# Splitting the low-part work of the last expert item's final weight unit between VectorE and GpSimd, with the semaphores that publish it

A Trainium2 kernel in raw Bass, reviewed for correctness before it was run.

## The reference

~~~python
import jax, jax.numpy as jnp
from jax import lax
import numpy as np
D_MODEL = 1024
BATCH = 1
SEQ = 256
DEPTH = 2
CHUNK = 64
EPS = 1e-6
HG_HEADS = 4
HG_DK = 128
HG_DV = 128
HG_WIDTH = HG_HEADS * HG_DV
SW_HEADS = 8
KV_HEADS = 2
GROUP = SW_HEADS // KV_HEADS
HEAD_DIM = 64
SW_WIDTH = SW_HEADS * HEAD_DIM
KV_WIDTH = KV_HEADS * HEAD_DIM
WINDOW = 128
W_CHUNKS = WINDOW // CHUNK
IN_WIDTH = 4 * HG_WIDTH + SW_WIDTH + 2 * KV_WIDTH + 2 * D_MODEL
D_FF = 3584
N_EXPERTS = 8
TOP_K = 2
N_DENSE = (DEPTH + 1) // 2
N_MOE = DEPTH // 2
PLE_DIM = 256
kernel_name = "hybrid_hgrn2_swa_moe_trunk"
def rms_norm(x, gain):
    xf = x.astype(jnp.float32)
    y = xf * lax.rsqrt(jnp.mean(xf * xf, axis=-1, keepdims=True) + EPS)
    return (y * gain.astype(jnp.float32)).astype(x.dtype)
def swiglu(h, wg, wu, wd):
    return (jax.nn.silu(h @ wg) * (h @ wu)) @ wd
def hgrn2_mixer(q, f_logit, inp, g, lb, norm_gain):
    B, S, _ = q.shape
    nc = S // CHUNK
    f = lb + (1.0 - lb) * jax.nn.sigmoid(f_logit.astype(jnp.float32))
    logf = jnp.log(f)
    k = 1.0 - f
    qf = jax.nn.silu(q.astype(jnp.float32))
    def to_chunks(t, d):
        return t.reshape(B, nc, CHUNK, HG_HEADS, d).transpose(1, 0, 3, 2, 4)
    tri = jnp.tril(jnp.ones((CHUNK, CHUNK), dtype=bool))
    def step(state, xs):
        qc, kc, ic, lfc = xs
        b = jnp.cumsum(lfc, axis=2)
        b_last = b[:, :, -1:, :]
        o_inter = jnp.einsum('bhtk,bhkv->bhtv', qc * jnp.exp(b), state)
        diff = b[:, :, :, None, :] - b[:, :, None, :, :]
        decay = jnp.exp(jnp.where(tri[:, :, None], diff, -jnp.inf))
        scores = jnp.einsum('bhtk,bhsk,bhtsk->bhts', qc, kc, decay)
        o_intra = jnp.einsum('bhts,bhsv->bhtv', scores, ic)
        new_state = (jnp.exp(b_last[:, :, 0, :])[..., None] * state
                     + jnp.einsum('bhsk,bhsv->bhkv', kc * jnp.exp(b_last - b), ic))
        return new_state, o_inter + o_intra
    init = jnp.zeros((B, HG_HEADS, HG_DK, HG_DV), jnp.float32)
    _, o = lax.scan(step, init, (to_chunks(qf, HG_DK), to_chunks(k, HG_DK),
                                 to_chunks(inp.astype(jnp.float32), HG_DV),
                                 to_chunks(logf, HG_DK)))
    o = o.transpose(1, 0, 3, 2, 4).reshape(B, S, HG_HEADS, HG_DV)
    o = rms_norm(o, norm_gain.reshape(HG_HEADS, HG_DV)).reshape(B, S, HG_WIDTH)
    return (o * jax.nn.silu(g.astype(jnp.float32))).astype(q.dtype)
def swa_mixer(q, k, v, q_gain, k_gain, sinks):
    B, S, _ = q.shape
    nc = S // CHUNK
    scale = HEAD_DIM ** -0.5
    q = rms_norm(q.reshape(B, S, SW_HEADS, HEAD_DIM), q_gain).astype(jnp.float32) * scale
    k = rms_norm(k.reshape(B, S, KV_HEADS, HEAD_DIM), k_gain).astype(jnp.float32)
    v = v.reshape(B, S, KV_HEADS, HEAD_DIM).astype(jnp.float32)
    pad = (W_CHUNKS - 1) * CHUNK
    def band(t):
        tp = jnp.pad(t, ((0, 0), (pad, 0), (0, 0), (0, 0)))
        tp = tp.reshape(B, nc + W_CHUNKS - 1, CHUNK, KV_HEADS, HEAD_DIM)
        return jnp.concatenate([tp[:, j:j + nc] for j in range(W_CHUNKS)], axis=2)
    qb = q.reshape(B, nc, CHUNK, KV_HEADS, GROUP, HEAD_DIM)
    kb, vb = band(k), band(v)
    s = jnp.einsum('bnqhgd,bnkhd->bnhgqk', qb, kb)
    key_chunk = (jnp.arange(nc)[:, None]
                 + (jnp.arange(W_CHUNKS * CHUNK) // CHUNK)[None, :] - (W_CHUNKS - 1))
    valid = key_chunk >= 0
    s = jnp.where(valid[None, :, None, None, None, :], s, -jnp.inf)
    sink = jnp.broadcast_to(
        sinks.astype(jnp.float32).reshape(KV_HEADS, GROUP)[None, None, :, :, None, None],
        s.shape[:-1] + (1,))
    probs = jax.nn.softmax(jnp.concatenate([s, sink], axis=-1), axis=-1)[..., :-1]
    o = jnp.einsum('bnhgqk,bnkhd->bnqhgd', probs, vb)
    return o.reshape(B, S, SW_WIDTH).astype(q.dtype)
def moe_swiglu(h, w_router, wg, wu, wd):
    B, S, D = h.shape
    t = h.reshape(B * S, D)
    logits = (t @ w_router).astype(jnp.float32)
    top_vals, top_idx = lax.top_k(logits, TOP_K)
    w = jax.nn.softmax(top_vals, axis=-1)
    gates = jnp.sum(jax.nn.one_hot(top_idx, N_EXPERTS, dtype=jnp.float32) * w[..., None], axis=1)
    def expert(acc, xs):
        g_e, wg_e, wu_e, wd_e = xs
        return acc + g_e[:, None].astype(t.dtype) * swiglu(t, wg_e, wu_e, wd_e), None
    acc, _ = lax.scan(expert, jnp.zeros_like(t), (gates.T, wg, wu, wd))
    return acc.reshape(B, S, D)
def setup_inputs(seed: int = 0) -> dict:
    key = jax.random.key(seed)
    ks = jax.random.split(key, 24)
    f32 = jnp.float32
    def nrm(k, shape, fan_in):
        return jax.random.normal(k, shape, f32) * fan_in ** -0.5
    def gain(k, shape):
        return 1.0 + 0.02 * jax.random.normal(k, shape, f32)
    return {
        "x": jax.random.normal(ks[0], (BATCH, SEQ, D_MODEL), f32),
        "p": jax.random.normal(ks[1], (DEPTH, BATCH, SEQ, PLE_DIM), f32),
        "lb_logits": jax.random.normal(ks[2], (DEPTH, HG_WIDTH), f32),
        "g_mix": gain(ks[3], (DEPTH, D_MODEL)),
        "w_in": nrm(ks[4], (DEPTH, D_MODEL, IN_WIDTH), D_MODEL),
        "q_norm": gain(ks[5], (DEPTH, HEAD_DIM)),
        "k_norm": gain(ks[6], (DEPTH, HEAD_DIM)),
        "sinks": 0.5 * jax.random.normal(ks[7], (DEPTH, SW_HEADS), f32),
        "hgrn_norm": gain(ks[8], (DEPTH, HG_WIDTH)),
        "w_pa": nrm(ks[9], (DEPTH, HG_WIDTH, D_MODEL), HG_WIDTH),
        "w_pb": nrm(ks[10], (DEPTH, SW_WIDTH, D_MODEL), SW_WIDTH),
        "w_o": nrm(ks[11], (DEPTH, D_MODEL, D_MODEL), D_MODEL),
        "g_ffn": gain(ks[12], (DEPTH, D_MODEL)),
        "w_dense_gate": nrm(ks[13], (N_DENSE, D_MODEL, D_FF), D_MODEL),
        "w_dense_up": nrm(ks[14], (N_DENSE, D_MODEL, D_FF), D_MODEL),
        "w_dense_down": nrm(ks[15], (N_DENSE, D_FF, D_MODEL), D_FF),
        "w_router": nrm(ks[16], (N_MOE, D_MODEL, N_EXPERTS), D_MODEL),
        "w_moe_gate": nrm(ks[17], (N_MOE, N_EXPERTS, D_MODEL, D_FF), D_MODEL),
        "w_moe_up": nrm(ks[18], (N_MOE, N_EXPERTS, D_MODEL, D_FF), D_MODEL),
        "w_moe_down": nrm(ks[19], (N_MOE, N_EXPERTS, D_FF, D_MODEL), D_FF),
        "g_ple": gain(ks[20], (DEPTH, D_MODEL)),
        "w_ple_gate": nrm(ks[21], (DEPTH, D_MODEL, D_MODEL), D_MODEL),
        "w_ple_up": nrm(ks[22], (DEPTH, PLE_DIM, D_MODEL), PLE_DIM),
    }
def reference(x, p, lb_logits, g_mix, w_in, q_norm, k_norm, sinks, hgrn_norm,
              w_pa, w_pb, w_o, g_ffn, w_dense_gate, w_dense_up, w_dense_down,
              w_router, w_moe_gate, w_moe_up, w_moe_down, g_ple, w_ple_gate, w_ple_up):
    lb_soft = jax.nn.softmax(lb_logits.astype(jnp.float32), axis=0)
    lb_all = jnp.cumsum(lb_soft, axis=0) - lb_soft[0]
    sizes = [HG_WIDTH] * 4 + [SW_WIDTH, KV_WIDTH, KV_WIDTH, D_MODEL, D_MODEL]
    split_points = np.cumsum(sizes)[:-1].tolist()
    for i in range(DEPTH):
        h = rms_norm(x, g_mix[i])
        proj = h @ w_in[i]
        qa, fa, ia, ga, qb, kb, vb, gate_a, gate_b = jnp.split(proj, split_points, axis=-1)
        ya = hgrn2_mixer(qa, fa, ia, ga, lb_all[i], hgrn_norm[i])
        yb = swa_mixer(qb, kb, vb, q_norm[i], k_norm[i], sinks[i])
        merged = (jax.nn.sigmoid(gate_a) * (ya @ w_pa[i])
                  + jax.nn.sigmoid(gate_b) * (yb @ w_pb[i]))
        x = x + merged @ w_o[i]
        h2 = rms_norm(x, g_ffn[i])
        if i % 2 == 0:
            j = i // 2
            x = x + swiglu(h2, w_dense_gate[j], w_dense_up[j], w_dense_down[j])
        else:
            j = i // 2
            x = x + moe_swiglu(h2, w_router[j], w_moe_gate[j], w_moe_up[j], w_moe_down[j])
        gate_p = jax.nn.sigmoid(rms_norm(x, g_ple[i]) @ w_ple_gate[i])
        x = x + gate_p * (p[i].astype(x.dtype) @ w_ple_up[i])
    return x
_drawn_inputs = setup_inputs
def setup_inputs(seed=0):
    import zlib
    import numpy as np
    out = dict(_drawn_inputs(seed))
    spreads = {}
    factors = {'q_norm': 6.389, 'k_norm': 3.697, 'sinks': 8.0, 'g_ple': 8.0}
    for name, (base, spread) in spreads.items():
        noise = np.random.default_rng([zlib.crc32(name.encode()), seed]).standard_normal(out[name].shape)
        drawn = base * np.exp(spread * noise) if base else spread * noise
        out[name] = __import__('jax').numpy.asarray(drawn.astype(out[name].dtype))
    for name, factor in factors.items():
        out[name] = (out[name] * factor).astype(out[name].dtype)
    return out
~~~

## The kernel before

This version passed the check below.

Parts that the change does not touch are left out, as marked.

~~~python
from contextlib import ExitStack
import concourse.bass as bass
from concourse import mybir
ALU = mybir.AluOpType
ACT = mybir.ActivationFunctionType
F32 = mybir.dt.float32
F32R = mybir.dt.float32r
I32 = mybir.dt.int32
U8 = mybir.dt.uint8
AX_X = mybir.AxisListType.X
P = 128
BANK = 512
EPS = 1e-6
CHUNK = 64
BLOCK = 32
HEADS = 4
SW_HEADS = 8
KV_HEADS = 2
HEAD_DIM = 64
TOP_K = 2
RAW_SLOTS = 6
SLOTS = 3
ROWS = 88
UNIT = 2048
WAKE = 9
MASKED = -1e30
F_LEAST = 1e-19
def build_trunk(nc, x_in, p_in, lb_logits, g_mix, w_in, q_norm, k_norm, sinks, hgrn_norm, w_pa, w_pb, w_o,
                g_ffn, w_dense_gate, w_dense_up, w_dense_down, w_router, w_moe_gate, w_moe_up, w_moe_down,
                g_ple, w_ple_gate, w_ple_up, out):
    _, SEQ, D = x_in.shape
    DEPTH = p_in.shape[0]
    PLE = p_in.shape[3]
    IN = w_in.shape[2]
    D_FF = w_dense_gate.shape[2]
    EXPERTS = w_moe_gate.shape[1]
    TILES = SEQ // P
    KD = D // P
    HW = HEADS * P
    SW = SW_HEADS * HEAD_DIM
    KV = KV_HEADS * HEAD_DIM
    STEPS = D_FF // BANK
    EXTRA = 5
    ITEMS = EXPERTS + EXTRA + 1
# ... lines 45 to 49 left out
    F, Q, G, QA, KVA, I, GATES = range(7)
    IN_COLUMNS = [(HW, BANK), (0, BANK), (3 * HW, BANK), (4 * HW, BANK), (4 * HW + SW, 2 * KV), (2 * HW, BANK)]
    COLUMN_BANK = [4, 2, 0, 2, 0, 2, 0, 0, 0, 0]
    IN_COLUMNS += [(4 * HW + SW + 2 * KV + c * BANK, BANK) for c in range(2 * D // BANK)]
    OUTS = len(IN_COLUMNS) * TILES
    PER_STEP = 2 * KD * BANK // UNIT + BANK // P * D // UNIT
    G_UNITS = KD * BANK // UNIT
    D_UNITS = BANK // P * D // UNIT
    PER_ITEM = STEPS * PER_STEP
# ... lines 59 to 68 left out
    MIX_UNITS = [in_units(i) + wide_units(w_pa[i]) + wide_units(w_pb[i]) + wide_units(w_o[i]) for i in range(DEPTH)]
    PLE_UNITS = [wide_units(w_ple_gate[i]) + wide_units(w_ple_up[i]) for i in range(DEPTH)]
    IN_UNITS = len(in_units(0))
    COLUMN_UNIT = [sum(KD * width // UNIT for _, width in IN_COLUMNS[:c]) for c in range(len(IN_COLUMNS) + 1)]
    GATE_UNITS = D * D // P // UNIT
    PA_AT, PB_AT = IN_UNITS, IN_UNITS + 2
    WO_AT = IN_UNITS + 4
# ... lines 76 to 88 left out
    DENSE_UNITS = mixer_units(w_dense_gate[0], w_dense_up[0], w_dense_down[0])
# ... lines 90 to 94 left out
    MOE = UP1 + 1
    MIX_AT = [MIX0, MIX1]
    END = MOE + GATE_UNITS
    LEVEL_HALF = [64, 32, 16, 8, 4, 2, 1, 128]
    LEVEL_COUNT = len(LEVEL_HALF)
    FIRST_PARTS = [(0, 0, 1), (0, 1, 1), (0, 2, 1), (0, 3, 1), (1, 0, 2), (1, 2, 2)]
    FIRST_ENDS = [(0, 3), (1, 2)]
    FIRST_COUNT = {(0, 0): 1, (0, 1): 2, (0, 2): 3, (1, 0): 4}
    TASKS = 2
    PIECES = [(0, 0), (1, 0), (0, 1), (1, 1)]
    WO0_OUT, DENSE_OUT, PLE0_OUT, WO1_OUT, PLE1_OUT = range(5)
    STAGE_OF_NORM = [None, WO0_OUT, DENSE_OUT, PLE0_OUT, WO1_OUT]
    P_BANK = [4, 7]
    OUT_BANK = 5
    NORM_BANK = [0, 0, 4]
# ... lines 110 to 115 left out
    with ExitStack() as ctx:
        def sb(name, shape, dt=F32):
            return ctx.enter_context(nc.sbuf_tensor(name, shape, dt))
        def sem(name):
            return ctx.enter_context(nc.semaphore(name))
# ... lines 121 to 166 left out
        LEVELS = [16, 8, 4, 2, 1]
# ... lines 168 to 183 left out
        BLOCKS = [slice(b * BLOCK, (b + 1) * BLOCK) for b in range(P // BLOCK)]
        CHUNKS = [slice(c * CHUNK, (c + 1) * CHUNK) for c in range(P // CHUNK)]
# ... lines 186 to 232 left out
        ps = ctx.enter_context(nc.psum_tensor("ps", [P, 8, BANK], F32))
        x_rows = nc.dram_tensor("x_rows", [SEQ + P, D], F32)
        x_sum = nc.dram_tensor("x_sum", [SEQ + P, D], F32)
        slot_rows = nc.dram_tensor("slot_rows", [P * ITEMS, 2], F32)
        GATE, UP, TRA, TRB = 4, 5, 6, 7
# ... lines 238 to 328 left out
        mergedT_high = sem("mergedT_high")
        mergedT_ready = sem("mergedT_ready")
        x_updated = sem("x_updated")
        silu_done = sem("silu_done")
        act_ready = sem("act_ready")
        act_transposed = sem("act_transposed")
        actT_high = sem("actT_high")
        actT_ready = sem("actT_ready")
        logits_done = sem("logits_done")
        logits_copied = sem("logits_copied")
        logits_turned = sem("logits_turned")
        top_ready = sem("top_ready")
        route_exps = sem("route_exps")
        chosen_ready = sem("chosen_ready")
        places_done = sem("places_done")
        routed = sem("routed")
        picks_ready = sem("picks_ready")
        gathered = sem("gathered")
        gatheredT_high = sem("gatheredT_high")
        gatheredT_ready = sem("gatheredT_ready")
        spread_ready = sem("spread_ready")
        slot_next_ready = sem("slot_next_ready")
        item_silu = sem("item_silu")
        item_act = sem("item_act")
        item_act_transposed = sem("item_act_transposed")
        item_actT_high = sem("item_actT_high")
        item_actT = sem("item_actT")
        item_y_done = sem("item_y_done")
        item_y_ready = sem("item_y_ready")
        last_y_high = sem("last_y_high")
        last_y_low = sem("last_y_low")
        end_unit_high = sem("end_unit_high")
        end_unit_low = sem("end_unit_low")
        sums_stored = sem("sums_stored")
        sum_token_ready = sem("sum_token_ready")
        x_summed = sem("x_summed")
        item_combined = sem("item_combined")
        item_added = sem("item_added")
        p_transposed = sem("p_transposed")
        pT_high = sem("pT_high")
        pT_ready = sem("pT_ready")
        ple_gate_ready = sem("ple_gate_ready")
        ple_up_tile0 = sem("ple_up_tile0")
        ple_up_taken = sem("ple_up_taken")
        stored = sem("stored")
        MIX_GAIN, FFN_GAIN, PLE_GAIN = 0, DEPTH * KD, 2 * DEPTH * KD
        HGRN_GAIN = 3 * DEPTH * KD
        LB_AT = HGRN_GAIN + DEPTH * HEADS
        Q_GAIN = LB_AT + DEPTH * HEADS
        K_GAIN = Q_GAIN + DEPTH
        PARAM_ROWS = K_GAIN + DEPTH
        PARAM_DMAS = 2 + 2 + 2
        MIX_ROWS = DEPTH * KD
        block = ctx.enter_context(nc.Block())
        @block.sync
        def _(sp):
            def load_unit(n, source, items=0):
                if n >= RAW_SLOTS:
                    sp.wait_ge(low_ready, n - RAW_SLOTS + 1 + items * PER_ITEM)
                k = source.shape[1]
                dst = raw[:, n % RAW_SLOTS, :].rearrange("p (k n) -> p k n", k=k)
                sp.dma_start(dst, source).then_inc(raw_filled[n % RAW_SLOTS], 16)
            for k in range(UNIT // BANK):
                cols = slice(k * SEQ, (k + 1) * SEQ)
                sp.dma_start(x[:, :, cols], x_in[0].rearrange("(t p) d -> p t d", p=P)[:, :, cols]).then_inc(x_loaded[k], 16)
                if k:
                    sp.dma_start(raw[:, 0, k * BANK:(k + 1) * BANK], MIX_UNITS[0][0][:, k, :]).then_inc(
                        raw_filled[0] if k == UNIT // BANK - 1 else first_filled[k], 16)
            load_unit(1, MIX_UNITS[0][1])
# ... lines 398 to 430 left out
            for piece, (t, half) in enumerate(PIECES):
                cols = slice(half * BANK, (half + 1) * BANK)
                sp.wait_ge(x_updated, 4 * PLE1_OUT + piece + 1)
                sp.dma_start(out[0, t * P:(t + 1) * P, cols], x[:, t, cols]).then_inc(stored, 16)
            sp.wait_ge(stored, 16 * len(PIECES))
        @block.gpsimd
        def _(pool):
            steps = [0]
            def link(ins):
                steps[0] += 1
                ins.then_inc(pool_step, 1)
                pool.wait_ge(pool_step, steps[0])
            nc.gpsimd.memset(ones[:, :], 1.0).then_inc(ones_written, 1)
            nc.gpsimd.memset(minus_half[:, :], -0.5)
            link(nc.gpsimd.memset(before[:, :, :], 1.0))
            nc.gpsimd.affine_select(out=before[:, :, :], in_=before[:, :, :], pattern=[[1, EXPERTS], [-1, EXPERTS]],
                                    compare_op=ALU.is_gt, fill=0.0, base=0, channel_multiplier=0)
            nc.gpsimd.iota(int_a, pattern=[[1, P]], base=0, channel_multiplier=0)
            nc.gpsimd.iota(int_b, pattern=[[0, P]], base=0, channel_multiplier=1).then_inc(pool_constants, 1)
            def norm_rstd(n):
                pool.wait_ge(squares_ready, TILES * (n + 1))
                link(nc.gpsimd.tensor_scalar(meansq[:, :], sumsq[:, :], 1.0 / D, EPS, ALU.mult, ALU.add))
                nc.gpsimd.tensor_tensor(rstd[:, :], meansq[:, :], minus_half[:, 0:TILES], ALU.pow).then_inc(rstd_ready, 1)
            def heads_rstd(n, heads):
                pool.wait_ge(head_sums, n + 1)
                nc.gpsimd.tensor_tensor(head_rstd[:, 0:heads], head_meansq[:, 0:heads], minus_half[:, 0:heads],
                                        ALU.pow).then_inc(head_rstds, 1)
            def window_values(layer):
# ... lines 459 to 462 left out
            def fetch_slots():
# ... lines 464 to 469 left out
                pool.wait_ge(sums_stored, 32)
                nc.gpsimd.memset(pool_spare[:, :], 0.0).then_inc(spare_written, 1)
                pool.wait_ge(codes_ready, 1)
                pool.wait_ge(entries_ready, 1)
                pool.wait_ge(slot_rows_stored, 16)
                for t in range(TILES):
                    for n in range(TOP_K):
                        pool.wait_ge(spare_written, TOP_K * t + n + 1)
                        nc.gpsimd.tensor_tensor(pool_spare[:, :], minus_half[:, 0:1], minus_half[:, 0:1],
                                                ALU.add).then_inc(spare_written, 1)
                        nc.gpsimd.indirect_dma_start(out=slot_rows[:, :], out_offset=bass.IndirectOffsetOnAxis(codes[:, t, n:n + 1], 0),
                                                     in_=entries[:, t, n, :], in_offset=None).then_inc(slot_rows_stored, 16)
                pool.wait_ge(slot_rows_stored, 16 + 16 * TILES * TOP_K)
                pool.wait_ge(spare_written, TILES * TOP_K + 1)
                nc.gpsimd.tensor_tensor(pool_spare[:, :], minus_half[:, 0:1], minus_half[:, 0:1], ALU.add).then_inc(spare_written, 1)
                pool.dma_start(slots[:, :, :], slot_rows[:, :].rearrange("(s i) c -> s i c", i=ITEMS)).then_inc(slot_rows_loaded, 16)
                spares = TILES * TOP_K + 2
                pool.wait_ge(routed, 1)
                count = pool.value_load(n_items_i[0:1, 0:1], min_val=EXPERTS, max_val=EXPERTS + EXTRA)
                with pool.Fori(0, count) as t:
                    pool.wait_ge(item_y_ready, t * 2 + 2)
                    pool.wait_ge(sums_stored, t * 16 + 32)
                    pool.wait_ge(sum_token_ready, t + 1)
                    pool.wait_ge(spare_written, t * 2 + spares)
                    nc.gpsimd.tensor_tensor(pool_spare[:, :], minus_half[:, 0:1], minus_half[:, 0:1],
                                            ALU.add).then_inc(spare_written, 1)
                    nc.gpsimd.indirect_dma_start(out=x_sum[:, :], out_offset=bass.IndirectOffsetOnAxis(sum_token[0:ROWS, 0:1], 0),
                                                 in_=y_rows[0:ROWS, :], in_offset=None, compute_op=ALU.add).then_inc(sums_stored, 16)
                    pool.wait_ge(tokens_ready, t + 1)
                    pool.wait_ge(spare_written, t * 2 + spares + 1)
                    nc.gpsimd.tensor_tensor(pool_spare[:, :], minus_half[:, 0:1], minus_half[:, 0:1],
                                            ALU.add).then_inc(spare_written, 1)
                    nc.gpsimd.indirect_dma_start(out=x_slots[0:ROWS, :], out_offset=None, in_=x_rows[:, :],
                                                 in_offset=bass.IndirectOffsetOnAxis(slot_token[0:ROWS, 0:1], 0)).then_inc(slots_loaded, 16)
                pool.wait_ge(sums_stored, count * 16 + 32)
                pool.wait_ge(spare_written, count * 2 + spares)
                nc.gpsimd.tensor_tensor(pool_spare[:, :], minus_half[:, 0:1], minus_half[:, 0:1], ALU.add).then_inc(spare_written, 1)
                pool.dma_start(x[:, :, :], x_sum[0:SEQ, :].rearrange("(t p) d -> p t d", p=P)).then_inc(x_summed, 16)
            for layer in range(DEPTH):
                norm_rstd(3 * layer)
                window_values(layer)
                heads_rstd(2 * layer, TILES * (SW_HEADS + KV_HEADS))
                heads_rstd(2 * layer + 1, TILES * HEADS)
                if layer == 0:
                    pool.wait_ge(pads_written, 1)
                    pool.dma_start(slot_rows[:, :].rearrange("(s i) c -> s i c", i=ITEMS), slots[:, :, :]).then_inc(slot_rows_stored, 16)
                if layer:
                    pool.wait_ge(merged_transposed, 4 * DEPTH)
                    pool.dma_start(gain_rows, g_ffn[layer:layer + 1, :].to_broadcast([P, D])).then_inc(gains_loaded, 16)
                    nc.gpsimd.memset(y_rows, 0.0).then_inc(item_y_ready, 2)
                norm_rstd(3 * layer + 1)
                if layer:
                    fetch_slots()
                norm_rstd(3 * layer + 2)
        @block.scalar
        def _(act_e):
            split = [0]
            def keep_up(used, items=0, end=None):
                while split[0] < (used + SLOTS if end is None else min(used + SLOTS, end)):
                    n = split[0]
                    act_e.wait_ge(raw_filled[n % RAW_SLOTS], 16 * (n // RAW_SLOTS + 1) + items * (16 * PER_ITEM // RAW_SLOTS))
                    if n >= SLOTS:
                        act_e.wait_ge(units_used, n - SLOTS + 1 + items * PER_ITEM)
                    nc.scalar.activation(w_hi[:, n % SLOTS, :], raw[:, n % RAW_SLOTS, :], ACT.Copy).then_inc(high_ready, 1)
                    split[0] += 1
            def take_p(layer):
                act_e.wait_ge(p_transposed, layer + 1)
                nc.scalar.activation(inner[0][:, 0:PLE * TILES], banks(P_BANK[layer]), ACT.Copy).then_inc(pT_high, 1)
            def norm(n, gain, used, items=0):
                def high(ks):
                    for k in ks:
                        if k % 2 == 0:
# ... lines 542 to 692 left out
            def experts():
# ... lines 694 to 712 left out
                def end_unit_high_parts(t):
                    n = split[0]
                    act_e.wait_ge(raw_filled[n % RAW_SLOTS], 16 * (n // RAW_SLOTS + 1) + t * (16 * PER_ITEM // RAW_SLOTS))
                    act_e.wait_ge(units_used, n - SLOTS + 1 + t * PER_ITEM)
                    for half, ready in ((0, end_unit_high), (1, high_ready)):
                        cols = slice(half * D, (half + 1) * D)
                        nc.scalar.activation(w_hi[:, n % SLOTS, cols], raw[:, n % RAW_SLOTS, cols], ACT.Copy).then_inc(ready, 1)
                    split[0] += 1
                def item(t, last=False):
# ... lines 722 to 726 left out
                    for s in range(STEPS):
                        keep_up(MOE + item_gate(s) + G_UNITS, t)
                        act_e.wait_ge(units_used, t * PER_ITEM + MOE + item_gate(s) + G_UNITS)
                        nc.scalar.activation(act[s % 2][0:ROWS], banks(GATE)[0:ROWS], ACT.Silu).then_inc(item_silu, 1)
                        if s:
# ... lines 732 to 740 left out
                    if last:
# ... lines 742 to 744 left out
                        keep_up(MOE + PER_ITEM - 1, t)
                        act_e.wait_ge(units_used, t * PER_ITEM + MOE + PER_ITEM)
                        nc.scalar.activation(last_y[0][1][0:ROWS], banks(1).rearrange("p (k s) -> p k s", k=4)[0:ROWS],
                                             ACT.Copy).then_inc(last_y_high, 1)
# ... lines 749 to 755 left out
                    for half in range(2):
# ... lines 757 to 759 left out
                        else:
                            act_e.wait_ge(units_used, t * PER_ITEM + MOE + PER_ITEM)
                        nc.scalar.activation(y_rows[0:ROWS, half * BANK:(half + 1) * BANK], banks(half)[0:ROWS],
                                             ACT.Copy).then_inc(item_y_ready, 1)
# ... lines 764 to 770 left out
            def embedding(layer, items=0):
# ... lines 772 to 784 left out
                else:
                    for piece, (t, half) in enumerate(PIECES):
                        if piece < 3:
                            act_e.wait_ge(out_pieces, 3 * PLE1_OUT + piece + 1)
                        else:
                            act_e.wait_ge(units_used, base + GATE_UNITS + items * PER_ITEM)
                        nc.scalar.activation(ple_gate[:, t, half * BANK:(half + 1) * BANK], banks(2 * t + half), ACT.Sigmoid,
                                             scale=rstd[:, t:t + 1]).then_inc(ple_gate_ready, 1)
            def load_first():
                act_e.dma_start(param_rows[MIX_GAIN:MIX_GAIN + DEPTH * KD, :],
                                g_mix.rearrange("l (k p) -> (l k) p", p=P)).then_inc(gains_first, 16)
                act_e.dma_start(raw[:, 0, 0:BANK], MIX_UNITS[0][0][:, 0, :]).then_inc(first_filled[0], 16)
            def first_high_part(part):
                n, k, count = FIRST_PARTS[part]
# ... lines 799 to 802 left out
                cols = slice(k * BANK, (k + count) * BANK)
                nc.scalar.activation(w_hi[:, n, cols], raw[:, n, cols], ACT.Copy).then_inc(
                    high_ready if (n, k) in FIRST_ENDS else first_high, 1)
            def first_norm():
# ... lines 807 to 839 left out
        def _(dve):
# ... lines 841 to 846 left out
            def keep_up(used, items=0, end=None):
                while split[0] < (used + SLOTS if end is None else min(used + SLOTS, end)):
                    n = split[0]
                    dve.wait_ge(high_ready, n + 1 + items * PER_ITEM)
                    nc.vector.tensor_tensor(w_lo[:, n % SLOTS, :], raw[:, n % RAW_SLOTS, :],
                                            w_hi[:, n % SLOTS, :].bitcast(F32), ALU.subtract).then_inc(low_ready, 1)
                    split[0] += 1
            def low(part, full, cols):
                return nc.vector.tensor_tensor(part[1][cols], full, part[0][cols].bitcast(F32), ALU.subtract)
            def first_constants():
                dve.wait_ge(pool_constants, 1)
                nc.vector.tensor_tensor(ident[:, :], int_a, int_b, ALU.is_equal).then_inc(vector_constants, 1)
                nc.vector.memset(sw_mask[:, :], 0.0)
                dve.wait_ge(params_transposed, 1)
# ... lines 861 to 867 left out
            def bound_exponents():
# ... lines 869 to 871 left out
                nc.vector.tensor_tensor(lb_tmp[:, 1, :], l0, lb_tmp[:, 0, :], ALU.subtract)
                nc.vector.tensor_tensor(lb_tmp[:, 2, :], l1, lb_tmp[:, 0, :], ALU.subtract).then_inc(lb_diffs, 1)
            def bounds():
                dve.wait_ge(lb_exps, 1)
# ... lines 876 to 989 left out
            def softmax_max(layer, a):
# ... lines 991 to 999 left out
                nc.vector.tensor_scalar(sw_negmax[:, :], sw_max[:, :], -1.0, None, ALU.mult)
                nc.vector.tensor_tensor(sw_sink[:, :], sink, sw_max[:, :], ALU.subtract).then_inc(sw_max_ready, 1)
            def attention_norm(layer, a):
                dve.wait_ge(sw_probs, TASKS * layer + a + 1)
# ... lines 1004 to 1130 left out
            def dense():
# ... lines 1132 to 1145 left out
                for part in range(2):
                    keep_up(DENSE0 + item_down(STEPS - 2) + part)
                    dve.wait_ge(actT_high, TILES * (STEPS - 1) + part + 1)
                    nc.vector.tensor_tensor(last_act(innerT[1], part), last_act_ps(part), last_act(innerT[0], part).bitcast(F32),
                                            ALU.subtract).then_inc(actT_ready, 1)
                keep_up(PLE0 - 2)
                add_to_x(DENSE_OUT, 0, PLE0, 2, PLE_GAIN)
            def route():
# ... lines 1154 to 1176 left out
                nc.vector.tensor_tensor(gate_w[:, :, :], logits[:, :, :], top[:, :].unsqueeze(2).to_broadcast([P, TILES, EXPERTS]),
                                        ALU.subtract).then_inc(top_ready, 1)
                nc.vector.tensor_scalar(over[:, :], count_ps, ROWS + 0.5, None, ALU.is_gt)
                link(nc.vector.tensor_scalar(over_twice[:, :], count_ps, 2 * ROWS + 0.5, None, ALU.is_gt))
# ... lines 1181 to 1196 left out
            def place_codes():
# ... lines 1198 to 1213 left out
                nc.vector.scalar_tensor_tensor(codes[:, :, 1], code_sum[:, :], -1.0, code_max[:, :], ALU.add,
                                               ALU.subtract).then_inc(codes_ready, 1)
            def place_gates():
                link(nc.vector.tensor_tensor(first_gate, gate_w[:, :, :], first_code, ALU.mult))
# ... lines 1218 to 1236 left out
            def first_slots():
                dve.wait_ge(slots_done, 1)
                table = banks(TRB)[:, 1:2]
                nc.vector.tensor_copy(slot_now[:, 0:1], banks(TRB)[:, 0:1])
                nc.vector.tensor_scalar(slot_now[:, 1:2], table, float(SEQ), None, ALU.add)
                nc.vector.tensor_scalar(slot_now[:, 2:3], table, float(SEQ - P), None, ALU.add)
                link(nc.vector.tensor_scalar(pad_now[:, :], table, 0.0, pad_row[:, 0:1], ALU.is_equal, ALU.mult))
                link(nc.vector.scalar_tensor_tensor(slot_token[:, :], table, float(SEQ), pad_now[:, :], ALU.add, ALU.add))
            def experts():
# ... lines 1246 to 1250 left out
                def item(t, first=False, last=False):
# ... lines 1252 to 1255 left out
                    for s in range(STEPS):
# ... lines 1257 to 1260 left out
                        if s:
                            actT_low_part(s - 1)
                        keep_up(MOE + item_up(s) + G_UNITS - (s > 0), t)
                        dve.wait_ge(units_used, t * PER_ITEM + MOE + item_up(s) + G_UNITS)
                        dve.wait_ge(item_silu, t * STEPS + s + 1)
                        nc.vector.scalar_tensor_tensor(act[s % 2][0:ROWS], act[s % 2][0:ROWS], slot_now[0:ROWS, 0:1], banks(UP)[0:ROWS],
                                                       ALU.mult, ALU.mult).then_inc(item_act, 1)
                        if first and s == 0:
                            over_experts()
                        if first and 0 < s < 4:
                            keep_up(MOE + item_up(s) + G_UNITS, t)
                        if first and s == 1:
                            place_codes()
                        if first and s == 2:
                            place_gates()
                        if first and s == 3:
                            extras()
                        if s == 4:
                            dve.wait_ge(slot_rows_loaded, 16)
                            dve.wait_ge(sums_stored, t * 16 + 48)
                            nc.vector.tensor_copy(sum_token[:, :], slot_token[:, :]).then_inc(sum_token_ready, 1)
                            dve.wait_ge(sum_token_ready, t + 2)
                            token = slots[:, bass.ds(t + 1, 1), 0]
                            nc.vector.tensor_copy(slot_token[:, :], token).then_inc(tokens_ready, 1)
                            nc.vector.tensor_copy(slot_next[:, 0:1], slots[:, bass.ds(t + 1, 1), 1])
                            nc.vector.tensor_copy(slot_next[:, 1:2], token)
                            nc.vector.tensor_scalar(slot_next[:, 2:3], token, -float(P), None,
                                                    ALU.add).then_inc(slot_next_ready, 1)
                        if s == STEPS - 1:
                            keep_up(MOE + item_up(s) + G_UNITS, t)
                            actT_low_part(s)
                        if last and s == STEPS - 1:
                            n = split[0]
                            for half in range(2):
                                if half == 0:
                                    dve.wait_ge(end_unit_high, 1)
                                else:
                                    dve.wait_ge(high_ready, n + 1 + t * PER_ITEM)
                                cols = slice(half * D, (half + 1) * D)
                                nc.vector.tensor_tensor(w_lo[:, n % SLOTS, cols], raw[:, n % RAW_SLOTS, cols],
                                                        w_hi[:, n % SLOTS, cols].bitcast(F32), ALU.subtract).then_inc(
                                                            low_ready if half else end_unit_low, 1)
                            split[0] += 1
                        elif s:
                            keep_up(MOE + item_down(s - 1) + D_UNITS - (s == STEPS - 1), t)
                    keep_up(MOE + PER_ITEM - D_UNITS, t)
                    if last:
                        for tile in range(TILES):
                            spot = nc.vector.tensor_scalar(spread[tile], column[:, :], slot_now[:, tile + 1:tile + 2], None,
                                                           ALU.is_equal)
                        spot.then_inc(spread_ready, 1)
                        return
                    dve.wait_ge(slot_next_ready, t + 1)
                    dve.wait_ge(item_act, t * STEPS + STEPS)
                    nc.vector.tensor_copy(slot_now[:, :], slot_next[:, :]).then_inc(slot_copied, 1)
                    for half in range(2):
                        dve.wait_ge(gatheredT_high, KD * (t + 1) + 4 * half + 4)
                        low(hT, banks(GATE + half).rearrange("p (k s) -> p k s", k=4)[:, :, 0:ROWS],
                            (slice(None), slice(4 * half, 4 * half + 4), slice(0, ROWS))).then_inc(gatheredT_ready, 1)
                    dve.wait_ge(slot_copied, t + 1)
                item(0, True)
                split[0] -= PER_ITEM
                dve.wait_ge(counted, 1)
                last_item = dve.value_load(n_items_i[0:1, 1:2], min_val=EXPERTS - 1, max_val=EXPERTS + EXTRA - 1)
                count = last_item + 1
                with dve.Fori(1, last_item) as t:
                    item(t)
                split[0] -= PER_ITEM
                item(last_item, last=True)
                split[0] -= PER_ITEM
                def last_low(half):
                    dve.wait_ge(last_y_high, half + 1)
                    nc.vector.tensor_tensor(last_y[1][half][0:ROWS], banks(half).rearrange("p (k s) -> p k s", k=4)[0:ROWS],
                                            last_y[0][half][0:ROWS].bitcast(F32), ALU.subtract).then_inc(last_y_low, 1)
                def add_last(piece):
                    tile, half = PIECES[piece]
                    dve.wait_ge(item_combined, piece + 1)
                    xv = x[:, tile, half * BANK:(half + 1) * BANK]
                    nc.vector.tensor_tensor(xv, xv, banks(2 * tile + half), ALU.add).then_inc(item_added, 1)
                last_low(0)
                dve.wait_ge(x_summed, 16)
                add_last(0)
                add_last(1)
                last_low(1)
# ... lines 1345 to 1347 left out
                add_last(3)
                return count
            def split_p(layer):
                dve.wait_ge(pT_high, layer + 1)
                low(inner, banks(P_BANK[layer]), (slice(None), slice(0, PLE * TILES))).then_inc(pT_ready, 1)
            def embedding(layer, items=0):
# ... lines 1354 to 1364 left out
                for piece, (t, half) in enumerate(PIECES):
# ... lines 1366 to 1377 left out
                    link(nc.vector.tensor_tensor(ple_gate[:, t, cols], ple_gate[:, t, cols], up, ALU.mult))
                    nc.vector.tensor_tensor(x[:, t, cols], x[:, t, cols], ple_gate[:, t, cols], ALU.add).then_inc(x_updated, 1)
            def first_low_part(part):
                n, k, count = FIRST_PARTS[part]
                if (n, k) in FIRST_ENDS:
                    dve.wait_ge(high_ready, n + 1)
                else:
                    dve.wait_ge(first_high, FIRST_COUNT[n, k])
                cols = slice(k * BANK, (k + count) * BANK)
                nc.vector.tensor_tensor(w_lo[:, n, cols], raw[:, n, cols], w_hi[:, n, cols].bitcast(F32),
                                        ALU.subtract).then_inc(low_ready if (n, k) in FIRST_ENDS else first_low, 1)
            first_constants()
            first_low_part(0)
# ... lines 1391 to 1416 left out
        def _(pe):
            def products(o, x_parts, x_cols, n, width, k, cols, first, last, items=0):
                parts = [a[:, n % SLOTS, :].rearrange("p (k n) -> p k n", n=width)[:, k, cols] for a in (w_hi, w_lo)]
                if (n, k) in FIRST_COUNT:
                    pe.wait_ge(first_low, FIRST_COUNT[n, k])
                elif k == 0 or (n, k) in FIRST_ENDS:
                    pe.wait_ge(low_ready, n + 1 + items * PER_ITEM)
                nc.tensor.matmul(o, x_parts[0][x_cols], parts[0], start=first, stop=False)
                nc.tensor.matmul(o, x_parts[0][x_cols], parts[1], start=False, stop=False)
                return nc.tensor.matmul(o, x_parts[1][x_cols], parts[0], start=False, stop=last)
            def piece_products_k(o, x_parts, x_cols, n, width, k, cols, first, last, items):
                return piece_products(o, x_parts, x_cols, n, k, cols, first, last)
            def piece_products(o, x_parts, x_cols, n, k, cols, first, last):
                parts = [a[:, n % SLOTS, :].rearrange("p (k n) -> p k n", n=D)[:, k, cols] for a in (w_hi, w_lo)]
                nc.tensor.matmul(o, x_parts[0][x_cols], parts[0], start=first, stop=False)
# ... lines 1432 to 1484 left out
            def last_unit(base, u, n_units, x_parts, bank0, items=0, ready=None, ready_at=0, ahead_of_last=None):
                if ready is not None:
                    pe.wait_ge(ready, ready_at + u + 1)
                for piece, (t, half) in enumerate(PIECES):
                    if ahead_of_last is not None and piece == 3:
                        ahead_of_last()
                    for kk in range(2):
                        k = 2 * u + kk
                        if piece == 0:
                            pe.wait_ge(low_ready, base + u + 1 + items * PER_ITEM)
                        last = piece_products(banks(bank0 + 2 * t + half), x_parts, columns(k, t), base + u, kk,
                                              slice(half * BANK, (half + 1) * BANK), k == 0, k == 2 * n_units - 1)
# ... lines 1497 to 1504 left out
            def first_products(k):
# ... lines 1506 to 1508 left out
                pe.wait_ge(hT_high, k + 1)
                pe.wait_ge(high_ready if whole else first_high, 1 if whole else FIRST_COUNT[0, k])
                for t in range(TILES):
                    nc.tensor.matmul(outs[t], hT[0][columns(k, t)], high, start=k == 0, stop=False)
                pe.wait_ge(low_ready if whole else first_low, 1 if whole else FIRST_COUNT[0, k])
                for t in range(TILES):
                    nc.tensor.matmul(outs[t], hT[0][columns(k, t)], low, start=False, stop=False)
# ... lines 1516 to 1617 left out
            def mixer(layer):
# ... lines 1619 to 1687 left out
                for piece, (t, half) in enumerate(PIECES):
                    if piece == 3:
                        flip_merged(layer, 0)
                    for k in range(4):
                        if piece == 0 and k % 2 == 0:
                            pe.wait_ge(low_ready, base + PB_AT + k // 2 + 1)
                        last = piece_products(banks(4 + 2 * t + half), hT, columns(4 + k, t), base + PB_AT + k // 2, k % 2,
                                              slice(half * BANK, (half + 1) * BANK), k == 0, k == 3)
# ... lines 1696 to 1801 left out
            def experts():
# ... lines 1803 to 1812 left out
                def item(t, is_last=False):
# ... lines 1814 to 1849 left out
                    if is_last:
                        pe.wait_ge(item_actT, t * STEPS + STEPS)
                        for k in range(4):
                            if k == 2:
                                pe.wait_ge(end_unit_low, 1)
                            if k == 3:
                                pe.wait_ge(low_ready, MOE + PER_ITEM + t * PER_ITEM)
                            last = down_tile(STEPS - 1, k, 0, k != 2)
                        last.then_inc(item_y_done, 1)
                        for k in range(2):
                            last = down_tile(STEPS - 1, k, 1)
                        last.then_inc(units_used, 1)
                        pe.wait_ge(spread_ready, 1)
                        pe.wait_ge(last_y_low, 1)
                        for tile in range(TILES):
# ... lines 1865 to 1894 left out
                return count
            def embedding(layer, count=0):
                n = 3 * layer + 2
                base = PLE0 if layer == 0 else MOE
# ... lines 1899 to 1924 left out
_INS = ["x", "p", "lb_logits", "g_mix", "w_in", "q_norm", "k_norm", "sinks", "hgrn_norm", "w_pa", "w_pb", "w_o",
        "g_ffn", "w_dense_gate", "w_dense_up", "w_dense_down", "w_router", "w_moe_gate", "w_moe_up", "w_moe_down",
        "g_ple", "w_ple_gate", "w_ple_up"]
def kernel(**inputs):
# ... lines 1929 to 1934 left out
    for name in _INS:
        a = _np.ascontiguousarray(inputs[name])
        arrays[f"in_{name}"] = a
        args.append(nc.dram_tensor(f"in_{name}", a.shape, _mybir.dt.from_np(a.dtype), kind="ExternalInput").ap())
    shape = inputs["x"].shape
    args.append(nc.dram_tensor("trunk_out", shape, _mybir.dt.float32, kind="ExternalOutput").ap())
# ... lines 1941 to 1944 left out
~~~

## The change

At the end of the last expert item, VectorE computes both halves of the final down-projection unit's low part, and TensorE is waiting for them. The change hands the second half to GpSimd, which has finished its gather and scatter loop by then, so the two halves can be computed in parallel. GpSimd signals `end_unit_pool`. VectorE builds `spread[0]`, waits for that signal, and lets the `spread[1]` instruction carry the `low_ready` increment that stands for the finished unit.

~~~diff
--- before.py
+++ after.py
@@ -358,8 +358,9 @@
         last_y_high = sem("last_y_high")
         last_y_low = sem("last_y_low")
         end_unit_high = sem("end_unit_high")
         end_unit_low = sem("end_unit_low")
+        end_unit_pool = sem("end_unit_pool")
         sums_stored = sem("sums_stored")
         sum_token_ready = sem("sum_token_ready")
         x_summed = sem("x_summed")
         item_combined = sem("item_combined")
@@ -504,8 +505,12 @@
                 pool.wait_ge(sums_stored, count * 16 + 32)
                 pool.wait_ge(spare_written, count * 2 + spares)
                 nc.gpsimd.tensor_tensor(pool_spare[:, :], minus_half[:, 0:1], minus_half[:, 0:1], ALU.add).then_inc(spare_written, 1)
                 pool.dma_start(x[:, :, :], x_sum[0:SEQ, :].rearrange("(t p) d -> p t d", p=P)).then_inc(x_summed, 16)
+                n = MOE + PER_ITEM - 1
+                pool.wait_ge(high_ready, count * PER_ITEM + MOE)
+                nc.gpsimd.tensor_tensor(w_lo[:, n % SLOTS, D:2 * D], raw[:, n % RAW_SLOTS, D:2 * D],
+                                        w_hi[:, n % SLOTS, D:2 * D].bitcast(F32), ALU.subtract).then_inc(end_unit_pool, 1)
             for layer in range(DEPTH):
                 norm_rstd(3 * layer)
                 window_values(layer)
                 heads_rstd(2 * layer, TILES * (SW_HEADS + KV_HEADS))
@@ -1290,26 +1295,19 @@
                             keep_up(MOE + item_up(s) + G_UNITS, t)
                             actT_low_part(s)
                         if last and s == STEPS - 1:
                             n = split[0]
-                            for half in range(2):
-                                if half == 0:
-                                    dve.wait_ge(end_unit_high, 1)
-                                else:
-                                    dve.wait_ge(high_ready, n + 1 + t * PER_ITEM)
-                                cols = slice(half * D, (half + 1) * D)
-                                nc.vector.tensor_tensor(w_lo[:, n % SLOTS, cols], raw[:, n % RAW_SLOTS, cols],
-                                                        w_hi[:, n % SLOTS, cols].bitcast(F32), ALU.subtract).then_inc(
-                                                            low_ready if half else end_unit_low, 1)
+                            dve.wait_ge(end_unit_high, 1)
+                            nc.vector.tensor_tensor(w_lo[:, n % SLOTS, 0:D], raw[:, n % RAW_SLOTS, 0:D],
+                                                    w_hi[:, n % SLOTS, 0:D].bitcast(F32), ALU.subtract).then_inc(end_unit_low, 1)
                             split[0] += 1
                         elif s:
                             keep_up(MOE + item_down(s - 1) + D_UNITS - (s == STEPS - 1), t)
                     keep_up(MOE + PER_ITEM - D_UNITS, t)
                     if last:
-                        for tile in range(TILES):
-                            spot = nc.vector.tensor_scalar(spread[tile], column[:, :], slot_now[:, tile + 1:tile + 2], None,
-                                                           ALU.is_equal)
-                        spot.then_inc(spread_ready, 1)
+                        nc.vector.tensor_scalar(spread[0], column[:, :], slot_now[:, 1:2], None, ALU.is_equal).then_inc(spread_ready, 1)
+                        dve.wait_ge(end_unit_pool, 1)
+                        nc.vector.tensor_scalar(spread[1], column[:, :], slot_now[:, 2:3], None, ALU.is_equal).then_inc(low_ready, 1)
                         return
                     dve.wait_ge(slot_next_ready, t + 1)
                     dve.wait_ge(item_act, t * STEPS + STEPS)
                     nc.vector.tensor_copy(slot_now[:, :], slot_next[:, :]).then_inc(slot_copied, 1)
~~~

## The check

The check is the build for the chip, then a run in the instruction-level simulator with its race detector on. The run must end, and the outputs must be finite and agree with the reference within bounds. The ways it can end:

A. it passes
B. a data race: two accesses to the same memory (SBUF, PSUM or DRAM) that nothing orders, a PSUM bank conflict among them
C. a semaphore race: a wait that different increments can meet, or an increment or clear that is not ordered with a wait and can change what the wait sees
D. deadlock or hang: instructions wait on each other for ever, whether the build finds the cycle, the simulator stops, or the run times out
E. NaN or inf turns up in an output or on the way
F. wrong values: finite, but they differ from the reference by more than the check allows
G. a read of memory that was never written or still holds another tile's data, or an access out of bounds
H. the build refuses the kernel: no space, an operand or instruction that the hardware rules do not allow, or a check of the builder such as low-precision accumulation
I. the chip stops the program with an error

## The review, before the run

**Constants.** D = 1024 and BANK = 512, so `G_UNITS` = 2, `D_UNITS` = 2, `PER_STEP` = 6, STEPS = 7 and `PER_ITEM` = 42. 42 is a multiple of both `SLOTS` = 3 and `RAW_SLOTS` = 6, so a unit keeps its slot from item to item. Let t be `last_item`, so count = t + 1.

**Pool's index and wait: safe.** `n = MOE + PER_ITEM - 1` is the unit VectorE reaches: `keep_up(MOE + item_up(s) + G_UNITS, t)` leaves `split[0]` at MOE+41. The wait `count * PER_ITEM + MOE` equals MOE+42+42t, the `high_ready` value after ScalarE's second half. Both halves of w_hi and raw are therefore present.

**Deadlock: none found.** Pool's loop needs `sum_token_ready` and `tokens_ready`, both produced at s == 4, apart from the first increment of `sum_token_ready`, which comes earlier. ScalarE's high part does not depend on Pool's subtract. VectorE's `end_unit_pool` wait comes before its `x_summed` wait, and Pool has already issued that DMA.

**raw reuse: safe.** The raw slot of MOE+41 would next be filled by MOE+47. The tail ends at MOE+45 in this numbering (`END = MOE + GATE_UNITS`).

**spread[1]: safe.** `spread_ready` now covers only `spread[0]`. TensorE also waits `last_y_low` before the spread loop, and VectorE issues `last_low(0)` after `spread[1]`.

**Operand rules.** The GpSimd subtract uses only SBUF operands, with the same shapes and bitcast as before. A small doubt remains over GpSimd producing the low-part dtype.

**Order of the low_ready increments: least trusted.** Between the end unit's first half and the new `low_ready` increment stands `keep_up(MOE + PER_ITEM - D_UNITS, t)`. It runs while `split[0] < MOE + 40 + 3`. After `split[0] += 1` the value is MOE+42, so it is not a no-op: it handles unit MOE+42, the first unit of the following embedding, and increments `low_ready`.

Values of `low_ready`, less 42t:
- After unit MOE+40: MOE+41.
- Before the change: the end unit's second half gave MOE+42, then the look-ahead unit gave MOE+43.
- After the change: the end unit's first half increments only `end_unit_low`. The look-ahead subtract gives MOE+42, and `spread[1]`, which follows `end_unit_pool`, gives MOE+43.

TensorE still has `pe.wait_ge(low_ready, MOE + PER_ITEM + t * PER_ITEM)` at k == 3, which is MOE+42. The look-ahead unit now meets it. `down_tile(STEPS - 1, 3, 0, ...)` then reads `w_lo[:, n % SLOTS, D:2 * D]`, the columns Pool writes.

No other edge orders the two:
- The look-ahead subtract waits only for `high_ready` at MOE+43+42t. ScalarE can produce that once `units_used` is MOE+40+42t, before TensorE starts these products.
- `end_unit_pool` is awaited only by VectorE, and later in its stream.
- `last_y_low` depends on `item_y_done`, which comes after the k == 3 product.

Pool's write and TensorE's read are therefore unordered.

**Timing may hide it.** At about 2.6 cycles per element (the Trainium skill, GPSIMD Engine Reference), Pool needs roughly 2.2 µs for 1024 columns. ScalarE's 2048-column copy and VectorE's 2048-column subtract take longer together, so the values could come out right. A detector that follows semaphore order reports the pair anyway.

**Semaphore race: unlikely.** `low_ready` is incremented only by VectorE, in program order, and `end_unit_pool` only by Pool. Each wait is met by one definite increment, but the k == 3 wait is met by the wrong one.

**Repair.** Raise TensorE's k == 3 wait by one, or place the `end_unit_pool` wait and its `low_ready` increment ahead of that `keep_up`.

Chances: A 7%, B 81%, C 3%, D 2%, E 1%, F 2%, G 1%, H 3%, I 0%.

Forecast: B

## The result

The version failed with a data race.

~~~text
RaceCondition: Single-core race (core 0)
READ(w_lo) without proper synchronization with prior op WRITE(w_lo) which is Pool instruction #82, but this READ is only synchronized with Pool instructions through #74.
Prior Instruction I-827 :  PL TensorTensor wait:S[high_ready]>=R[Pool_tmp_824] out=[dt.float32r@w_lo_set+5120:[[6144, 128], [1, 1024]]] in=[dt.float32@raw_set+11264:[[12288, 128], [1, 1024]], dt.float32@w_hi_set+5120:[[6144, 128], [1, 1024]]] op=AluOpType.subtract  update:S[end_unit_pool]++1
Current Instruction I-9199 :  PE Matmult out=[dt.float32@ps_set:[[4096, 128], [1, 512]]] in=[dt.float32r@w_lo_set+5120:[[6144, 128], [1, 512]], dt.float32r@inner_hi_set+768:[[1024, 128], [1, 128]]] start_tensor_calc=False stop_tensor_calc=False tile_size=(128, 128) tile_position=(0, 0) 
~~~

## The repair

A later version passed the same check. Against the failing version:

~~~diff
--- before.py
+++ after.py
@@ -1296,23 +1296,24 @@
                             actT_low_part(s)
                         if last and s == STEPS - 1:
                             n = split[0]
                             dve.wait_ge(end_unit_high, 1)
                             nc.vector.tensor_tensor(w_lo[:, n % SLOTS, 0:D], raw[:, n % RAW_SLOTS, 0:D],
                                                     w_hi[:, n % SLOTS, 0:D].bitcast(F32), ALU.subtract).then_inc(end_unit_low, 1)
                             split[0] += 1
                         elif s:
                             keep_up(MOE + item_down(s - 1) + D_UNITS - (s == STEPS - 1), t)
-                    keep_up(MOE + PER_ITEM - D_UNITS, t)
                     if last:
                         nc.vector.tensor_scalar(spread[0], column[:, :], slot_now[:, 1:2], None, ALU.is_equal).then_inc(spread_ready, 1)
                         dve.wait_ge(end_unit_pool, 1)
                         nc.vector.tensor_scalar(spread[1], column[:, :], slot_now[:, 2:3], None, ALU.is_equal).then_inc(low_ready, 1)
+                    keep_up(MOE + PER_ITEM - D_UNITS, t)
+                    if last:
                         return
                     dve.wait_ge(slot_next_ready, t + 1)
                     dve.wait_ge(item_act, t * STEPS + STEPS)
                     nc.vector.tensor_copy(slot_now[:, :], slot_next[:, :]).then_inc(slot_copied, 1)
                     for half in range(2):
                         dve.wait_ge(gatheredT_high, KD * (t + 1) + 4 * half + 4)
                         low(hT, banks(GATE + half).rearrange("p (k s) -> p k s", k=4)[:, :, 0:ROWS],
                             (slice(None), slice(4 * half, 4 * half + 4), slice(0, ROWS))).then_inc(gatheredT_ready, 1)
                     dve.wait_ge(slot_copied, t + 1)
~~~

## Which parts matter

Each of these was run through the same check:

- only the part of the repair at lines 1305 to 1305 (from `keep_up(MOE + PER_ITEM - D_UNITS, t)`) of the failing version: passed the check
- only the part of the repair at lines 1310 to 1310 (from `return`) of the failing version: failed with a data race, as before

## Why

The fault lies in the position of `keep_up(MOE + PER_ITEM - D_UNITS, t)` relative to the increment that the change moved. The failing lines, in VectorE's program order for the last item, do the following:

1. The subtract over columns `0:D` of the end unit increments `end_unit_low`. Then `split[0] += 1`.
2. `keep_up(MOE + PER_ITEM - D_UNITS, t)` runs.
3. `spread[0]` increments `spread_ready`.
4. `dve.wait_ge(end_unit_pool, 1)`.
5. `spread[1]` increments `low_ready`.

With `PER_ITEM` = 42, `D_UNITS` = 2 and `SLOTS` = 3, step 2 loops while `split[0] < MOE + 43`. Step 1 leaves `split[0]` at MOE+42, so step 2 handles one unit, MOE+42. That subtract also ends in `.then_inc(low_ready, 1)`.

Leaving out the term 42t, `low_ready` stands at MOE+41 after unit MOE+40. Before the change, the end unit's second half raised it to MOE+42 and the look-ahead unit to MOE+43. After the change the look-ahead unit raises it to MOE+42, and `spread[1]` raises it to MOE+43.

TensorE was not changed. At k == 3 it still waits `pe.wait_ge(low_ready, MOE + PER_ITEM + t * PER_ITEM)`, which is MOE+42. The look-ahead unit can satisfy that wait, and it depends on `high_ready`, not on Pool's subtract. `end_unit_pool` is awaited only by VectorE, in step 4. No edge therefore leads from Pool's write to TensorE's read.

The tool's offsets match. A partition of `w_lo` holds 3 × 2048 = 6144 elements. Pool's write starts at 5120 = 2 × 2048 + 1024 and covers 1024 elements, which is slot 2, columns `D:2 * D`. The matmul reads 512 elements from the same offset, which is the first half of the k == 3 rows. TensorE is synchronised with Pool only through #74, and the write is #82.

The full repair moves `keep_up` below the `spread[1]` instruction. In the last item, `low_ready` then reaches MOE+42 only on `spread[1]`, which VectorE issues after `end_unit_pool`. The order becomes Pool's write, `end_unit_pool`, `spread[1]`, `low_ready` and then TensorE's read. This cures the fault and does not merely quiet the checker, because the wait again stands for the end unit.

The runs of parts show which lines do it:

- Removing the early `keep_up` (line 1305) passed alone. That removal is the cure.
- Adding the later `keep_up` and the second `if last:` (line 1310) failed alone with the same race. The early call had already advanced `split[0]` to MOE+43, so the added call finds nothing to do.

The later call has nothing to do with the race. It keeps the look-ahead at the item's end. Without it, unit MOE+42 falls to a later `keep_up`. Whether that costs time is not shown.

Raising TensorE's k == 3 wait by one, as the review offered, would also follow from the arithmetic, but it is not run.

The evidence does not settle which instruction Pool #74 is, nor whether the values in the failing run were right. The definitions of `item_up` and `item_down` are left out. The count of `split[0]` rests on TensorE's wait for MOE+42 on this unit in the passing version, and it agrees with the runs of parts.

## On a chip

It could do harm, since nothing in the code makes TensorE wait for Pool's subtract before the k == 3 products: a late Pool subtract would let the k == 3 products read stale bytes of the `w_lo` slot and give finite wrong values with no error. Timing may hide it, because the look-ahead unit's copy and subtract together take longer than Pool's 1024 columns at the rate in the Trainium skill, "GPSIMD Engine Reference". However, the Trainium skill, "SBUF — State Buffer", says a VectorE instruction with two SBUF inputs and a GpSimd instruction reading SBUF can block each other; no chip run is shown.

## The review in hindsight

The review was right in both letter and cause. The deciding step was to evaluate the untouched line between the moved parts: "After `split[0] += 1` the value is MOE+42, so it is not a no-op". From there it listed the values of `low_ready` before and after, held them against TensorE's unchanged wait, and named the very columns, `w_lo[:, n % SLOTS, D:2 * D]`, that the tool reported.

It then looked for any other edge that could order the pair and found none, which turned a suspicion into a forecast. Its second remedy, putting the `end_unit_pool` wait and its increment ahead of `keep_up`, is the order that the passing version uses.

One gap is small. The timing paragraph adds engine durations without the shared SBUF port, on which Pool's subtract may be held back by VectorE's. This did not bear on the verdict.

## What to carry to other kernels

When an increment of a counting semaphore is moved later in an engine's stream, list every other increment of that semaphore between the old place and the new one. Each of them now brings the count to a value lower by the moved increment, and a waiter that was not edited may be released by the wrong event. A look-ahead helper such as `keep_up` that counts on the same semaphore must be evaluated with real numbers before it is taken to do nothing. When work passes to another engine, trace the edge from its write to every reader.
